# A change to a kernel

A Trainium2 kernel in raw Bass. Each change is traced through the code before it is run; then its result is given, and at the end why.

## The inputs

From the reference program:

~~~python
D_MODEL = 1024
BATCH = 1
SEQ = 1024
DEPTH = 1
N_MIXERS = 2
N_HGRN_LAYERS = (DEPTH + N_MIXERS - 1) // N_MIXERS
N_ATTN_LAYERS = (DEPTH - 1 + N_MIXERS - 1) // N_MIXERS
HGRN_HEAD_DIM = 128
HGRN_HEADS = D_MODEL // HGRN_HEAD_DIM
HGRN_CHUNK = 64
ATTN_HEADS = 16
ATTN_HEAD_DIM = D_MODEL // ATTN_HEADS
DILATED_GROUPS = ((128, 1), (512, 4), (2048, 16))
N_GROUPS = len(DILATED_GROUPS)
ATTN_BLOCK = 128
MLP_HIDDEN = 4 * D_MODEL
NORM_EPS = 1e-6
MIX_WIDTH = D_MODEL
CONV_WIDTH = MIX_WIDTH // 2
CONV_GROUPS = 8
CONV_K = 3
RET_WIDTH = MIX_WIDTH - CONV_WIDTH
RET_HEADS = 4
RET_HEAD_DIM = RET_WIDTH // RET_HEADS
RET_CHUNK = 128
ROPE_BASE = 10000.0
D_FF = 4 * D_MODEL
IN_COLS = 3 * CONV_WIDTH + 4 * RET_WIDTH
_drawn_inputs = setup_inputs
def setup_inputs(seed=0):
    out = dict(first_inputs(seed))
    for name, value in second_inputs(seed + 1).items():
        if name != "x":
            out[name + "_2"] = value
    return out
def setup_inputs(seed=0):
    import zlib
    import numpy as np
    out = dict(_drawn_inputs(seed))
    spreads = {}
    factors = {'hgrn_out_norm': 3.254, 'ret_norm_g_2': 3.215, 'norm_mlp': 2.721, 'conv_norm_g_2': 2.883}
    for name, (base, spread) in spreads.items():
        noise = np.random.default_rng([zlib.crc32(name.encode()), seed]).standard_normal(out[name].shape)
        drawn = base * np.exp(spread * noise) if base else spread * noise
        out[name] = __import__('jax').numpy.asarray(drawn.astype(out[name].dtype))
    for name, factor in factors.items():
        out[name] = (out[name] * factor).astype(out[name].dtype)
    return out
~~~

## The kernel

This version passes the check below. Parts that the changes do not touch are left out, as marked.

~~~python
from contextlib import ExitStack
import numpy as np
import concourse.bass as bass
from concourse import mybir
ALU = mybir.AluOpType
ACT = mybir.ActivationFunctionType
F32 = mybir.dt.float32
F32R = mybir.dt.float32r
U8 = mybir.dt.uint8
P = 128
D = 1024
S = 1024
KT = D // P
HALF = 512
NH = S // HALF
BLK = 128
NB = S // BLK
EPS = 1e-6
# ... lines 19 to 32 stand in the diff
PAIR_PRODUCTS = 6 * PAIRS
UP_PAIRS = FF // (2 * P)
MLP_PAIRS = [2 * UP_PAIRS - 1 + PAIRS * n for n in GROUPS]
GROUP_PAIRS = PAIRS + 4
X_WINO = 4
B12 = 7
SWAPPED = (T2, T3, T4)
PARKS = [n + 1 for n in GROUPS]
# ... lines 41 to 43 left out
U_MLP1 = U_OUT1 + KT
U_IN2 = U_MLP1 + MLP_UNITS[0]
U_G2 = U_IN2 + 3 * HEADS2
U_CONV = U_G2 + HEADS2
U_OUT2 = U_CONV + 3 * CONV_TILES
U_MLP2 = U_OUT2 + KT
UNITS = U_MLP2 + MLP_UNITS[1]
HG_ORDER = ("v", "L7", "L0", "k", "L1", "kv", "L2", "T", "L3", "o", "L4", "L5", "L6", "back")
HG_NEWER = ("L0", "L1", "L2", "L3", "L4", "L5", "L6")
HG_OLDER = tuple(x for x in HG_ORDER if x not in HG_NEWER)
# ... lines 54 to 61 left out
T_CONV = T_RET + len(RET_ORDER) * HEADS2
T_NORM3 = T_CONV + 2 * CONV_TILES
# ... lines 64 to 66 left out
def hgrn_step(n, name):
    order = HG_ORDER
    if isinstance(n, int):
        order = {1: HG_NEWER, HEADS1 + 1: HG_OLDER}.get(n, HG_ORDER)
# ... lines 71 to 98 left out
def build(nc, stream, x_t, gains, conv_w, lower_bound, head_rows, head_scalars, rope, ident_in, ones_in, masks_in, x_park, op_park, out_t):
    with ExitStack() as ctx:
# ... lines 101 to 111 left out
        def sem(name):
            return ctx.enter_context(nc.semaphore(name))
        KB = 1024
        at_x, at_r0, at_r1 = room(32 * KB), room(88 * KB), room(64 * KB)
        x_res = place("x_res", [P, KT, S], at=at_x)
# ... lines 117 to 120 left out
        w_hi = place("w_hi", [P, 2, KT, P], F32R)
        at_w_lo = room(8 * KB)
        w_lo = place("w_lo", [P, 2, KT, P], F32R, at=at_w_lo)
# ... lines 124 to 130 left out
        work = place("work", [P, 4, HALF], at=at_work)
# ... lines 132 to 135 left out
        sig = place("sig", [P, NH, HALF], at=at_sig)
        sq_sum_g = place("sq_sum_g", [P, NH, HALF], at=at_inv)
# ... lines 138 to 170 left out
        s12 = [place(f"w_s12_{slot}", [P, 4, P], at=at_w_lo + (slot * KT + 4) * P * 4) for slot in range(2)]
# ... lines 172 to 178 left out
        for op, m, half in ((B11, 4, 0), (T1, 4, 1), (B21, 6, 0), (B22, 6, 1)):
# ... lines 180 to 209 left out
        prod_ps = ctx.enter_context(nc.psum_tensor("prod_ps", [P, 4, HALF], F32))
        side_ps = ctx.enter_context(nc.psum_tensor("side_ps", [P, 2, S], F32))
        w_landed = [sem("w_landed0"), sem("w_landed1")]
# ... lines 213 to 218 left out
        high_made = sem("high_made")
        w_split = sem("w_split")
        tiles_used = sem("tiles_used")
        prod = sem("prod")
        evac = sem("evac")
# ... lines 224 to 231 left out
        w_sum = sem("w_sum")
# ... lines 233 to 259 left out
        sq_ready = sem("sq_ready")
        norm_sum = sem("norm_sum")
# ... lines 262 to 267 stand in the diff
        qk_ready = sem("qk_ready")
        level_mixed = sem("level_mixed")
# ... lines 270 to 285 left out
        near_banks = [banks[n] for n in (0, 1, 2, 3)]
        far_banks = [banks[n] for n in (4, 1, 5, 3)]
        bank_a, bank_b, bank_c = [banks[4], banks[2]], banks[5], banks[3]
        near_h = [stage[:, n] for n in range(4)]
        far_h = [op_raw[B21 + n // 2][:, n % 2] for n in range(4)]
        def plain_h(m):
            return [plain_raw[:, m + n % 2, (n // 2) * HALF:(n // 2 + 1) * HALF] for n in range(4)]
# ... lines 293 to 300 left out
            return stage[:, 0] if half else last_sq[:]
        early_product = side_ps[:, 0, HALF:S]
# ... lines 303 to 308 stand in the diff
        @block.sync
        def _(sp):
            def load_unit(u, slot):
                sp.dma_start(w_raw[:, slot], stream[bass.ds(u, 1)].rearrange("u p k m -> (u p) k m")
                             ).then_inc(w_landed[slot], 16)
            def load_units(first, end):
                with sp.Fori(first // 2, end // 2) as i:
                    for slot in range(2):
                        sp.wait_ge(w_split, i * 2 + (slot - 1))
                        load_unit(i * 2 + slot, slot)
            def load_first(u, part):
                ks = slice(part * KT // 4, (part + 1) * KT // 4)
                sp.dma_start(w_raw[:, u, ks], stream[u, :, ks]).then_inc(first_landed[u][part], 16)
# ... lines 322 to 346 left out
            def mlp(u_before, u0, index):
# ... lines 348 to 351 left out
                def fetch_behind(g, r, u, n):
                    if n < 2:
                        sp.wait_ge(up_prod, at(g, 14, 7 * (first_up + r) + (3, 5)[n]))
                    else:
                        sp.wait_ge(prod, at(g, 16, 2 * (u0 + u) + 4))
                    fetch_x(n)
# ... lines 358 to 392 left out
                sp.wait_ge(op_parked, 16 * len(SWAPPED) * (index + 1))
                groups, down = GROUPS[index], PLAIN_DOWN[index]
# ... lines 395 to 414 stand in the diff
                    tok = slice(half * HALF, (half + 1) * HALF)
                    sp.wait_ge(final_tile, half * KT + k + 1)
                    sp.dma_start(out_t[k, :, tok], x_res[:, k, tok]).then_inc(stored, 16)
            sp.wait_ge(stored, 16 * NH * KT)
        @block.gpsimd
        def _(pool):
            def split_unit(u, slot, slot_free=None):
                pool.wait_ge(w_landed[slot], (u - slot) * 8 + 16)
                if slot_free is not None:
                    pool.wait_ge(*slot_free)
                elif not (isinstance(u, int) and u < 2):
                    pool.wait_ge(prod, u * 2 - 2)
                pool.sem_inc(high_begun, 1)
                nc.gpsimd.tensor_copy(w_hi[:, slot], w_raw[:, slot]).then_inc(high_made, 1)
                pool.wait_ge(high_made, u + 1)
                for part in range(4):
                    ks = slice(part * KT // 4, (part + 1) * KT // 4)
                    low = nc.gpsimd.tensor_tensor(w_lo[:, slot, ks], w_raw[:, slot, ks],
                                                  w_hi[:, slot, ks].bitcast(F32), ALU.subtract)
                low.then_inc(w_split, 1)
            def split_after_late_start(u, slot, seen):
                pool.wait_ge(w_landed[slot], (u - slot) * 8 + 16)
                pool.wait_ge(tiles_used, seen)
                early, last = slice(0, KT - 1), slice(KT - 1, KT)
# ... lines 439 to 447 left out
            def split_units(first, end):
                with pool.Fori(first // 2, end // 2) as i:
                    for slot in range(2):
                        split_unit(i * 2 + slot, slot)
            def split_pair(u, slot, q):
                pool.wait_ge(w_landed[slot], (u - slot) * 8 + 16)
                def low(dst, src, high, highs):
                    pool.wait_ge(w_high, q * 4 + highs)
                    return nc.gpsimd.tensor_tensor(dst, src, high.bitcast(F32), ALU.subtract)
# ... lines 457 to 466 left out
            def split_upper(u, r):
                pool.wait_ge(w_landed[1], u * 8 + 8)
                pool.wait_ge(prod, u * 2 - 2)
                pool.sem_inc(high_begun, 1)
                nc.gpsimd.tensor_copy(w_hi[:, 1, 0:4], w_raw[:, 1, 0:4]).then_inc(upper_high, 1)
                pool.wait_ge(upper_high, r + 1)
                for ks in (slice(0, 2), slice(2, 4)):
                    low = nc.gpsimd.tensor_tensor(w_lo[:, 1, ks], w_raw[:, 1, ks], w_hi[:, 1, ks].bitcast(F32),
                                                  ALU.subtract)
                low.then_inc(upper_split, 1)
                nc.gpsimd.tensor_copy(w_hi[:, 1, 4:8], w_raw[:, 1, 4:8]).then_inc(high_made, 1)
                pool.wait_ge(high_made, u + 1)
                for ks in (slice(4, 6), slice(6, 8)):
                    low = nc.gpsimd.tensor_tensor(w_lo[:, 1, ks], w_raw[:, 1, ks], w_hi[:, 1, ks].bitcast(F32),
                                                  ALU.subtract)
                low.then_inc(w_split, 1)
            def split_both(u, q):
                def low(dst, src, high, highs):
                    pool.wait_ge(w_high, q * 4 + highs)
                    return nc.gpsimd.tensor_tensor(dst, src, high.bitcast(F32), ALU.subtract)
                for slot in range(2):
                    pool.wait_ge(w_landed[slot], u * 8 + 16)
                    for ks in (slice(0, 2), slice(2, 4)):
                        part = low(w_lo[:, slot, ks], w_raw[:, slot, ks], w_hi[:, slot, ks], 1 + slot)
                    part.then_inc(w_parts, 1)
# ... lines 492 to 500 stand in the diff
                        part = low(s34_lo[slot][:, ks], s34[slot][:, ks], more_hi[slot][:, ks], 5 + slot)
                    part.then_inc(w_parts, 1)
                for slot in range(2):
                    low(a22_lo[slot][:], w_raw[:, slot, 6:8], more_hi[slot][:, 4:6], 7 + slot).then_inc(w_split, 1)
                    pool.sem_inc(high_made, 1)
            def split_mlp(u0, index):
# ... lines 507 to 509 left out
                def group(g, q):
                    split_both(at(g, 8, u0 + 4), at(g, GROUP_PAIRS, q + 3))
                    for p in range(PAIRS):
                        split_pair(at(g, 8, u0 + 6 + p), p % 2, at(g, GROUP_PAIRS, q + 5 + p))
                    in_turn(at(g, 8, u0 + 10), at(g, GROUP_PAIRS, q + 9))
                q, groups, down = index * MLP_PAIRS[0], GROUPS[index], u0 + PLAIN_DOWN[index]
                split_pair(u0, 0, q)
                split_upper(u0 + 1, index)
                in_turn(u0 + 2, q + 1)
# ... lines 519 to 532 stand in the diff
                    pool.wait_ge(first_landed[u][part], 16)
                    high = nc.gpsimd.tensor_copy(w_hi[:, u, ks], w_raw[:, u, ks])
# ... lines 535 to 537 left out
                    else:
                        high.then_inc(high_made, 1)
                        pool.wait_ge(high_made, u + 1)
                    low = nc.gpsimd.tensor_tensor(w_lo[:, u, ks], w_raw[:, u, ks], w_hi[:, u, ks].bitcast(F32),
                                                  ALU.subtract)
                    low.then_inc(first_split[u] if part < 3 else w_split, 1)
            split_units(2, U_OUT1 + 2)
            split_after_late_start(U_OUT1 + 2, 0, 1)
# ... lines 546 to 552 stand in the diff
            split_mlp(U_MLP2, 1)
        @block.tensor
        def _(pe):
            def begin(u, slot, half):
                if half == 0:
                    pe.wait_ge(w_split, u + 1)
                if not (isinstance(u, int) and u < 2):
                    pe.wait_ge(evac, u * 2 + (half - 3))
            def tiles(slot, half, region, ks, count=None, into=None):
                into = prod_ps[:, 2 * slot + half] if into is None else into
                act = slice(half * HALF, (half + 1) * HALF)
                for k in ks:
                    if count is not None:
                        pe.wait_ge(*count(k, half))
                    w_h, w_l = w_hi[:, slot, k], w_lo[:, slot, k]
                    a_h, a_l = hi[region][:, k, act], lo[region][:, k, act]
                    nc.tensor.matmul(into, w_h, a_h, start=(k == 0), stop=False)
                    nc.tensor.matmul(into, w_h, a_l, start=False, stop=False)
                    last = nc.tensor.matmul(into, w_l, a_h, start=False, stop=(k == KT - 1))
                return last
            def product(u, slot, half, region, count=None, mid=None):
                begin(u, slot, half)
                tiles(slot, half, region, range(KT // 2), count)
                if mid is not None:
                    mid()
                tiles(slot, half, region, range(KT // 2, KT), count).then_inc(prod, 1)
# ... lines 579 to 590 left out
            def units(u0, pairs, region, first=0):
                with pe.Fori(first, pairs) as j:
                    for slot in range(2):
                        for half in range(NH):
                            product(j * 2 + (u0 + slot), slot, half, region)
# ... lines 596 to 781 left out
            def end_spread(half):
                t = T_NORM4 + 2 * half + 1
                if half == 0:
# ... lines 785 to 793 stand in the diff
                        if count is not None:
                            pe.wait_ge(*count(k, half))
                        at_w = 4 * (m % 2) + k
                        w_h, w_l = w_hi[:, m // 2 % 2, at_w], w_lo[:, m // 2 % 2, at_w]
                        a_h, a_l = hi[1][:, k, act], lo[1][:, k, act]
                        nc.tensor.matmul(into, w_h, a_h, start=k == 0, stop=False)
                        nc.tensor.matmul(into, w_h, a_l, start=False, stop=False)
# ... lines 801 to 810 stand in the diff
                    piece(n, range(WINO)).then_inc(prod, 1)
                pe.wait_ge(w_split, u + 1)
                pe.wait_ge(evac, 2 * u - 4)
                for n in (0, 2, 3):
                    piece(n, (0, 1), h_count)
                pe.wait_ge(evac, 2 * u - 2)
                piece(1, (0, 1), h_count)
                for n in range(4):
                    piece(n, (2,), h_count)
                for n in range(4):
# ... lines 821 to 826 stand in the diff
                whole(14)
                whole(15)
                end_sums(1)
                end_spread(1)
            def mlp(u0, index, before, h_before, t_norm, count, roots):
                first_group, first_up, first_pair = index * GROUPS[0], index * UP_PAIRS, index * MLP_PAIRS[0]
# ... lines 833 to 838 left out
                def first(g, p):
                    parts(g, 5 + p, 1)
                    if p == 0:
                        ready(g, B11)
                        pe.wait_ge(evac, at(g, 16, 2 * (u0 + 4)))
# ... lines 844 to 846 left out
                def fourth(g, p):
                    u = u0 + 6 + p
                    pe.wait_ge(w_split, at(g, 8, u + 1))
# ... lines 850 to 932 left out
                def up_pair(g, r, q, u, into, both_split=True, new=False, behind_down=False, fetched=False, in_last=None):
# ... lines 934 to 975 left out
                    pe.wait_ge(w_split, at(g, 8, u + 1))
                    half(b_u, 0, A22, T4, False, None).then_inc(prod, 2)
                    if in_last is not None:
                        in_last()
                    pe.wait_ge(w_split, at(g, 8, u + 2))
                    half(b_u, 1, A22, T4, False, None, 3).then_inc(prod, 2)
                def group(g):
                    up_pair(g, 2, 3, 4, near_banks, in_last=lambda: first(g, 0))
                    pairs(g)
                    up_pair(g, 3, 9, 10, far_banks, both_split=False, behind_down=True, fetched=True)
                first_up_pair(u0, near_banks, lambda: norm_sums(t_norm, count), lambda: norm_spread(t_norm + 1, roots))
                up_pair(0, 1, 1, 2, far_banks, both_split=False, new=True)
                groups, u = GROUPS[index], u0 + PLAIN_DOWN[index]
                with pe.Fori(0, groups - 1) as g:
                    group(g)
# ... lines 991 to 1013 stand in the diff
                if name == "v":
                    pe.wait_ge(v_t_ready, n + 1)
# ... lines 1016 to 1024 left out
            def ret_new(n, name):
# ... lines 1026 to 1029 left out
                    blocks_128(pair, lambda c: r_k[:, c * BLK:(c + 1) * BLK],
                               lambda c: r_q[:, c * BLK:(c + 1) * BLK])
                else:
# ... lines 1033 to 1038 stand in the diff
                    sums((T_NORM2 + n) % 2, total, chunks=half_chunks(half), finished=half == 1)
            def both_norms():
                pe.wait_ge(rms_paired, 1)
                norm_spread(T_NORM2 + 2, HEADS1 + 3, 1)
                spread((T_NORM2 + 3) % 2)
            def ret_iteration(n, par, first=False):
                u = n * 3 + U_IN2
# ... lines 1046 to 1093 left out
            for j in range(CONV_TILES):
                for part in range(3):
                    u = U_CONV + 3 * j + part
                    product(u, u % 2, 0, 0)
                    if j and part == 1:
                        conv_spread(j - 1)
                    product(u, u % 2, 1, 0, mid=(lambda: conv_sums(j - 1)) if j and part == 0 else None)
            late_start(U_OUT2, 1, by_tile_then_half(u_ready, 64),
# ... lines 1102 to 1108 stand in the diff
                return slice(half * HALF, (half + 1) * HALF)
            def bank(slot, half):
                return prod_ps[:, 2 * slot + half]
            def wait_prod(u, half):
                dve.wait_ge(prod, u * 2 + (half + 1))
# ... lines 1114 to 1118 left out
            def factor(t, chunks=slice(0, NB)):
                nc.vector.tensor_scalar(one_norm[:, chunks], done_step(t)[:, chunks], 1.0 / D, EPS,
                                        ALU.mult, ALU.add).then_inc(taken(t), 1)
# ... lines 1122 to 1127 left out
            def scaled(dst, u, slot, half, product=None):
                wait_prod(u, half)
                nc.vector.tensor_tensor(dst, bank(slot, half) if product is None else product, inv_rms[:, tokens(half)], ALU.mult
                                        ).then_inc(evac, 1)
# ... lines 1132 to 1134 left out
            def add_squares(half, slot, total, count):
                dve.wait_ge(sq_ready, count)
                return nc.vector.tensor_tensor(total[:, half], total[:, half], work[:, slot], ALU.add)
# ... lines 1138 to 1209 left out
            def hgrn_iteration(n, par):
# ... lines 1211 to 1260 left out
                def second(j):
# ... lines 1262 to 1264 left out
                    elif j >= 4:
                        dve.wait_ge(q_sig, n * 2 + (j - 3))
                        q = h_q[par][:, tokens(j - 4)]
                        last = nc.vector.scalar_tensor_tensor(q, q, float(P) ** -0.5, sig[:, j - 4],
# ... lines 1269 to 1286 left out
                if older:
# ... lines 1288 to 1290 left out
                    for c in range(1, NB - 1):
                        dve.drain()
                        last = nc.vector.scalar_tensor_tensor(
# ... lines 1294 to 1352 left out
            def advance(u0, make_operand, gain_row, high_before, sq_before, with_gain=False):
                dve.drain()
                nc.vector.memset(sq_sum[:], 0.0)
                if with_gain:
                    nc.vector.memset(sq_sum_g[:], 0.0)
                def finish(m, half, low_last=False):
                    n = 2 * m + half + 1
                    if make_operand and not low_last:
# ... lines 1361 to 1367 stand in the diff
                        low_part(x_res, m, half, 0, gain_row, high_before + n)
                for m in range(KT):
                    for half in range(NH):
# ... lines 1371 to 1373 left out
                        nc.vector.tensor_tensor(x_res[:, m, tokens(half)], bank(m % 2, half),
                                                x_res[:, m, tokens(half)], ALU.add).then_inc(evac, 1)
                        if m or half:
                            finish(*divmod(2 * m + half - 1, 2))
                if with_gain:
                    dve.drain()
                    dve.sem_inc(norm_sum, 1)
                finish(KT - 1, 1, with_gain)
                dve.drain()
                dve.sem_inc(norm_sum, 1)
            X_ORDER = (B11, T1, B21, B22, T2, T3, T4)
            def weight_sums(landed, slot_free, slot):
                dve.wait_ge(w_landed[slot], landed)
# ... lines 1387 to 1400 left out
            def advance_to_mlp(u0, index, gain_row, high_before, sq_before, t_norm, reload=False):
# ... lines 1402 to 1411 left out
                def low(op):
                    dve.wait_ge(x_high, index * 7 + X_ORDER.index(op) + 1)
                    nc.vector.tensor_tensor(xop_lo[op][:], xop_raw[op][:], xop_hi[op][:].bitcast(F32), ALU.subtract
                                            ).then_inc(u_ready, 2 if op == T4 else 1)
# ... lines 1416 to 1453 left out
                for n, (op, other) in enumerate(((T2, T1), (T3, B12))):
                    dve.wait_ge(x_parked[n], 16 * (index * PARKS[0] + 1))
                    for kk in range(2):
                        part = nc.vector.scalar_tensor_tensor(
# ... lines 1458 to 1467 left out
            def mlp(u0, index, h_before, t_norm, finish):
# ... lines 1469 to 1471 left out
                def low(op, g):
                    dve.wait_ge(s_high, at(g, 7, 7 * first_group + H_ORDER.index(op) + 1))
                    src = stage_b11 if op == B11 else op_raw[op][:]
                    nc.vector.tensor_tensor(op_lo[op][:], src, op_hi[op][:].bitcast(F32), ALU.subtract
                                            ).then_inc(s_ready, 1)
# ... lines 1477 to 1490 left out
                def finish_up(g, r, u, b, h, before22=nothing, before12=nothing, before21=nothing, before11=nothing,
                              start=False):
                    b_u, b_v, b_w, b_z = b
                    c11, c21, c12, c22 = h
                    u += u0
                    def wait_up(n):
                        dve.wait_ge(up_prod, at(g, 14, 7 * (first_up + r) + n))
                    def end_c12():
                        nc.vector.tensor_tensor(c12, b_v, c21, ALU.add)
                        dve.drain()
                        relu(c12, c12, 1).then_inc(evac, 2)
                    def end_c21():
                        dve.wait_ge(up_copied, at(g, 8, 4 * (first_up + r) + 4))
                        nc.vector.tensor_tensor(c21, c21, inv_ps[:, tokens(0)], ALU.mult).then_inc(evac, 2)
                    before11()
                    wait_up(4)
                    nc.vector.tensor_tensor(c12, b_w, c12, ALU.add)
                    if start:
                        dve.wait_ge(side_done, t_norm + 2)
                    dve.drain()
                    relu(c11, c12, 0).then_inc(h_made, 1)
                    wait_up(5)
                    nc.vector.tensor_tensor(c22, b_u, c22, ALU.add).then_inc(up_taken, 1)
                    before22()
                    dve.drain()
                    if start:
                        wait_up(6)
                        nc.vector.tensor_tensor(c22, b_z, c22, ALU.add)
                        dve.drain()
                    relu(c22, c22, 1).then_inc(h_made, 1)
                    before12()
                    wait_up(7)
                    end_c12()
                    before21()
                    end_c21()
# ... lines 1526 to 1536 left out
                def sums_behind(g, r, u, slot):
                    return lambda: sums(g, u + slot, slot, behind_p6(g, r))
                def more_sums_behind(g, r):
                    for slot in range(2):
                        more_weight_sums(slot, behind_p3(g, r))
                def near_phase(g):
# ... lines 1543 to 1553 left out
                    def before21():
# ... lines 1555 to 1557 left out
                    finish_up(g, 2, 4, near_banks, near_h, lambda: low(B22, g), before21=before21,
                              before11=sums_behind(g, 2, 6, 0))
# ... lines 1560 to 1588 left out
                def far_phase(g):
# ... lines 1590 to 1593 left out
                    finish_up(g, 3, 10, far_banks, far_h, sums_behind(g, 3, 12, 1),
                              before21=lambda: more_sums_behind(g, 3), before11=sums_behind(g, 3, 12, 0))
# ... lines 1596 to 1606 left out
                groups = GROUPS[index]
# ... lines 1608 to 1612 left out
                g = groups - 1
# ... lines 1614 to 1616 left out
                def plain_lows(m, h):
                    for n, (k, half) in enumerate(PLAIN_ORDER[2 * m:2 * m + 4]):
                        dve.wait_ge(h_high, h_before + 2 * m + n + 1)
# ... lines 1620 to 1641 stand in the diff
            nc.vector.tensor_scalar(tok_rms[:, 0, :, 0], done_step(t)[:, 0:NB], 1.0 / D, EPS,
                                    ALU.mult, ALU.add).then_inc(taken(t), 1)
# ... lines 1644 to 1681 left out
            def ret_states(n):
# ... lines 1683 to 1685 left out
                for c in range(1, NB - 1):
                    dve.drain()
                    last = nc.vector.scalar_tensor_tensor(
# ... lines 1689 to 1830 left out
            def last_advance(u0):
# ... lines 1832 to 1841 left out
                def add(n):
# ... lines 1843 to 1870 left out
                add(first_half + 2)
                take(first_half + 3)
                finals(0, range(3, 4))
                add(first_half + 3)
                half_summed()
                finals(0, range(4, 6))
# ... lines 1877 to 1883 stand in the diff
            act.dma_start(lb[:, 0], lower_bound).then_inc(params_in, 16)
            act.dma_start(cw[:], conv_w).then_inc(params_in, 16)
            act.dma_start(r_c1[:], head_scalars).then_inc(params_in, 16)
            def tokens(half):
                return slice(half * HALF, (half + 1) * HALF)
            act.wait_ge(warm, 1)
            nc.scalar.activation(sig[:, 1, 0:8], sig[:, 0, 0:8], ACT.Square)
# ... lines 1891 to 1894 left out
            def first_square(n):
                if n >= 4:
                    act.wait_ge(sq_added, n - 3)
                nc.scalar.activation(work[:, n % 4], x_in[:, n % KT, tokens(n // KT)], ACT.Square).then_inc(sq_ready, 1)
# ... lines 1899 to 2047 left out
            def advance(u0, make_operand, gain_row, with_gain=False):
                for m in range(KT):
                    for half in range(NH):
                        act.wait_ge(evac, 2 * (u0 + m) + half + 1)
                        if make_operand:
                            high_part(x_res, m, half, gain_row)
                        slot = 2 * ((half + 1) % 2)
# ... lines 2055 to 2061 stand in the diff
            def high_s12(slot, sums_made):
                act.wait_ge(w_sum, sums_made)
                nc.scalar.activation(w_hi[:, slot, 4:8], s12[slot][:], ACT.Copy).then_inc(w_high, 1)
            def high_s34(slot, sums_made):
                act.wait_ge(w_sum, sums_made)
                nc.scalar.activation(more_hi[slot][:, 0:4], s34[slot][:], ACT.Copy).then_inc(w_high, 1)
            def high_a22(slot):
                nc.scalar.activation(more_hi[slot][:, 4:6], w_raw[:, slot, 6:8], ACT.Copy).then_inc(w_high, 1)
            def weight_highs(landed, slot_free, slot, sums_before, fourth=None):
                act.wait_ge(w_landed[slot], landed)
                act.wait_ge(prod, slot_free)
# ... lines 2073 to 2114 left out
            def mlp(u0, index, count, finish):
# ... lines 2116 to 2122 left out
                def copy(g, r, n, dst, src):
                    act.wait_ge(up_prod, at(g, 14, 7 * (first_up + r) + n))
                    nc.scalar.activation(dst, src, ACT.Copy).then_inc(up_copied, 1)
                def relu_copy(g, r, u, h, b):
                    act.wait_ge(prod, at(g, 16, 2 * (u0 + u) + 4))
                    nc.scalar.activation(h[1], b[0], ACT.Relu).then_inc(up_copied, 1)
                def first_copies(g, r, b, h):
                    copy(g, r, 1, h[2], b[0])
                    copy(g, r, 2, h[3], b[1])
                def squares_early(g, r, h, then=None):
                    for n, at_h in enumerate((0, 3)):
                        act.wait_ge(h_made, at(g, 4, 2 * (first_up + r) + n + 1))
# ... lines 2135 to 2141 stand in the diff
                        then(2)
                    if between is not None:
                        between()
# ... lines 2145 to 2152 stand in the diff
                        then(3)
                def landed(g, u, slot):
                    act.wait_ge(w_landed[slot], at(g, 64, (u0 + u - slot) * 8 + 16))
                def unit_free(g, u):
                    act.wait_ge(prod, at(g, 16, 2 * (u0 + u) - 2))
# ... lines 2158 to 2161 left out
                def fourth_done(g, p):
                    act.wait_ge(down_prod, at(g, PAIR_PRODUCTS, first_group * PAIR_PRODUCTS + pair_index(p, "P4")))
# ... lines 2164 to 2172 left out
                def both_first_highs(g, r, q, u):
                    up_done(g, r, 4)
                    for slot in range(2):
                        landed(g, u + slot, slot)
                        high_raw(slot)
                    for slot in range(2):
                        high_s12(slot, summed(g, q, 1 + slot))
                def both_last_highs(g, q, u):
                    for slot in range(2):
                        high_s34(slot, summed(g, q, 3 + slot))
                    for slot in range(2):
                        unit_free(g, u + slot)
                        high_a22(slot)
# ... lines 2186 to 2264 left out
                squares_late(0, 0, 0, near_h, near_banks, between=far_first_unit,
                             behind=lambda: copy(-1, 3, 1, far_h[2], far_banks[0]))
                far_phase(-1)
                groups = GROUPS[index]
                with act.Fori(0, groups - 1) as g:
                    near_phase(g)
                    far_phase(g)
                g = groups - 1
                near_phase(g)
                def plain_high(n, h):
# ... lines 2275 to 2310 stand in the diff
            act.dma_start(r_c[:], head_rows).then_inc(ret_consts_in, 16)
            act.dma_start(r_cos[:], rope[0]).then_inc(ret_consts_in, 16)
# ... lines 2313 to 2338 left out
            roots = HEADS1 + HEADS2 + CONV_TILES + 3
# ... lines 2340 to 2347 left out
def pair_index(p, name):
    first = ("P1", "P5", "P6", "P2", "P3")
    later = ("P1", "P5", "P4 of last", "P6", "P2", "P3")
# ... lines 2351 to 2375 left out
    half = P // 2
# ... lines 2377 to 2380 left out
def unit(w, row, col):
    return w[row:row + D, col:col + P].reshape(KT, P, P).transpose(1, 0, 2)
def by_tile(v):
    return np.asarray(v).reshape(-1, P).T
def kernel(**inputs):
# ... lines 2386 to 2390 left out
    blocks = [(a["hgrn_w_in"][0], 0, part * D + h * P) for h in range(HEADS1) for part in (2, 1, 0)]
# ... lines 2392 to 2396 left out
    def upper_unit(w, row, col):
        block = w[row:row + X_WINO * P, col:col + 2 * P]
        return block.reshape(X_WINO, P, 2, P).transpose(1, 2, 0, 3).reshape(P, KT, P)
    def mlp_units(w1, w2, index):
        def up_pair(tile):
            return [pair_unit(w1, row * P, tile * P) for row in (0, X_WINO)]
        units = [pair_unit(w1, 0, 0), upper_unit(w1, X_WINO * P, 0)] + up_pair(2)
        groups = GROUPS[index]
        for g in range(groups):
            tile = (g + 1) * WINO
# ... lines 2407 to 2418 stand in the diff
    blocks += [(a["w_in_2"], 0, part * conv + j * P) for j in range(CONV_TILES) for part in (1, 2, 0)]
    w_out_2 = np.concatenate([a["w_out_2"][conv:], a["w_out_2"][:conv]])
    blocks += [(w_out_2, 0, m * P) for m in range(KT)]
    blocks[after_mlp:] = [unit(*block) for block in blocks[after_mlp:]]
    blocks += mlp_units(a["w_up_2"], a["w_down_2"], 1)
    for n, block in enumerate(blocks):
# ... lines 2425 to 2455 left out
~~~

## The check

Each version is built for the chip and then run in the instruction-level simulator with its race detector on. The run must end, and the outputs must be finite and agree with the reference within bounds. A version can fail by a data race, a semaphore race, a deadlock, NaN or inf, wrong values, a read of memory that it has not written, or a refusal by the build. The simulator fills memory that was never written with NaN and refuses most reads of bytes that still belong to an earlier tile.

## Change 1, to the kernel above

~~~diff
--- before.py
+++ after.py
@@ -19,14 +19,14 @@
 FF = 4 * D
 WINO = 4
 WINO_K = WINO * P
-GROUPS = (6, 7)
+GROUPS = (7, 7)
 PAIRS = KT // 2
 HEADS1 = D // P
 HEADS2 = 4
 CONV_TILES = 4
 CONV_GROUP = 64
 LEVELS = 8
-PLAIN_DOWN = (4 + 8 * GROUPS[0] + 4, 4 + 8 * GROUPS[1])
+PLAIN_DOWN = [4 + 8 * n for n in GROUPS]
 MLP_UNITS = (PLAIN_DOWN[0] + KT, PLAIN_DOWN[1] + PAIRS)
 B11, T1, B21, B22, T3, T2, T4 = range(7)
 A11, A12, S1, S2, S3, S4, A22 = range(7)
@@ -262,6 +262,7 @@
         var_ready = sem("var_ready")
         root_ready = sem("root_ready")
         sq_added = sem("sq_added")
+        gained_added = sem("gained_added")
         h_high = sem("h_high")
         h_ready = sem("h_ready")
         q_sig, gates, g_sig = sem("q_sig"), sem("gates"), sem("g_sig")
@@ -303,6 +304,7 @@
         WARM_PRODUCTS = 2
         def half_chunks(half):
             return range(half * NB // 2, (half + 1) * NB // 2)
+        TILE_ORDER = [(m, half) for m in range(KT) for half in range(NH)]
         LAST_ORDER = [(m, half) for m in range(KT - 4) for half in range(NH)]
         LAST_ORDER += [(m, half) for half in range(NH) for m in range(KT - 4, KT)]
         block = ctx.enter_context(nc.Block())
@@ -395,20 +397,17 @@
                 with sp.Fori(0, groups - 1) as g:
                     group(g)
                 group(groups - 1)
-                for n in range(2 if index else -2, 4 if index else 2):
+                for n in range(2, 4):
                     load_next(u0 + down + n, n % 2)
                 for n in range(len(SWAPPED)):
-                    if index:
-                        fetch_behind(groups - 1, 3, 10, n)
-                    else:
-                        fetch_behind(groups, 3, 6, n)
+                    fetch_behind(groups - 1, 3, 10, n)
             for k in range(KT):
                 u = U_OUT1 + k
                 sp.wait_ge(w_split, u - 1)
                 load_unit(u, u % 2)
                 sp.dma_start(x_res[:, k], x_t[k]).then_inc(x_again[k], 16)
             mlp(U_OUT1, U_MLP1, 0)
-            load_units(U_MLP1 + PLAIN_DOWN[0] + 2, U_MLP2)
+            load_units(U_IN2, U_MLP2)
             mlp(U_OUT2, U_MLP2, 1)
             for half in range(NH):
                 for k in range(KT):
@@ -492,9 +491,7 @@
                 for n in range(2):
                     for slot in range(2):
                         ks = slice(4 + 2 * n, 6 + 2 * n)
-                        if n:
-                            pool.wait_ge(w_sum, q * 2 + 3 + slot)
-                        low(w_lo[:, slot, ks], s12[slot][:, 2 * n:2 * n + 2], w_hi[:, slot, ks], 3 + slot
+                        low(w_lo[:, slot, ks], s12[slot][:, 2 * n:2 * n + 2], w_hi[:, slot, ks], 3 + 2 * n + slot
                             ).then_inc(w_parts, 1)
                 for slot in range(2):
                     for ks in (slice(0, 2), slice(2, 4)):
@@ -519,14 +516,33 @@
                 with pool.Fori(0, groups - 1) as g:
                     group(g, q)
                 group(groups - 1, q)
-                if not index:
-                    split_both(down - 4, q + MLP_PAIRS[0] - 4)
-                    split_both(down - 2, q + MLP_PAIRS[0] - 2)
                 for slot in range(2):
                     split_unit(down + slot, slot, (up_prod, 7 * ((index + 1) * UP_PAIRS - 1) + 4))
                 if index:
                     for j in range(2, PAIRS):
                         split_unit(down + j, j % 2, (prod, 2 * down + 4 * (j - 1)))
+                    return
+                def add_gained(m):
+                    pool.wait_ge(sq_ready, 32 + 4 * m + 4)
+                    if m:
+                        pool.wait_ge(gained_added, m)
+                    nc.gpsimd.tensor_tensor(sq_sum_g[:, 1], sq_sum_g[:, 1], sig[:, m % 2], ALU.add
+                                            ).then_inc(gained_added, 1)
+                add_gained(0)
+                split_unit(down + 2, 0, (prod, 2 * down + 4))
+                add_gained(1)
+                add_gained(2)
+                split_unit(down + 3, 1, (prod, 2 * down + 8))
+                pool.sem_inc(w_split, PAIRS)
+                pool.sem_inc(high_made, PAIRS)
+                for slot in range(2):
+                    pool.sem_inc(w_landed[slot], 16 * PAIRS // 2)
+                add_gained(3)
+                add_gained(4)
+                split_unit(U_IN2, 0, (prod, 2 * down + 12))
+                for m in range(5, KT):
+                    add_gained(m)
+                split_unit(U_IN2 + 1, 1)
             for u in range(2):
                 for part in range(4):
                     ks = slice(part * KT // 4, (part + 1) * KT // 4)
@@ -546,7 +562,7 @@
             split_after_late_start(U_OUT1 + 3, 1, 2)
             split_units(U_OUT1 + 4, U_MLP1)
             split_mlp(U_MLP1, 0)
-            split_units(U_MLP1 + PLAIN_DOWN[0] + 2, U_OUT2 + 2)
+            split_units(U_IN2 + 2, U_OUT2 + 2)
             split_after_late_start(U_OUT2 + 2, 0, 3)
             split_after_late_start(U_OUT2 + 3, 1, 4)
             split_units(U_OUT2 + 4, U_MLP2)
@@ -785,9 +801,9 @@
                     all_taken(t)
                 pe.wait_ge(root_ready, HEADS1 + HEADS2 + CONV_TILES + 5 + half)
                 spread(t % 2, chunks=half_chunks(half))
-            def last_down(u, h_count):
+            def last_down(u, h_count, order):
                 def piece(n, ks, count=None):
-                    m, half = LAST_ORDER[n]
+                    m, half = order[n]
                     act = slice(half * HALF, (half + 1) * HALF)
                     into = prod_ps[:, 2 * (m % 2) + half]
                     for k in ks:
@@ -801,10 +817,10 @@
                         mm = nc.tensor.matmul(into, w_l, a_h, start=False, stop=k == WINO - 1)
                     return mm
                 def bank_of(n):
-                    m, half = LAST_ORDER[n]
+                    m, half = order[n]
                     return m % 2, half
                 def whole(n):
-                    m, half = LAST_ORDER[n]
+                    m, half = order[n]
                     pe.wait_ge(w_split, u + m // 2 + 1)
                     ahead = [p for p in range(n) if bank_of(p) == bank_of(n)][-1]
                     pe.wait_ge(evac, 2 * u + ahead + 1)
@@ -821,6 +837,10 @@
                     piece(n, (3,), h_count).then_inc(prod, 1)
                 for n in range(4, 13):
                     whole(n)
+                if order is not LAST_ORDER:
+                    for n in range(13, 16):
+                        whole(n)
+                    return
                 end_sums(0)
                 whole(13)
                 end_spread(0)
@@ -991,23 +1011,7 @@
                 group(groups - 1)
                 def h_count(k, half):
                     return h_ready, h_before + PLAIN_ORDER.index((k, half)) + 1
-                if index:
-                    return last_down(u, h_count)
-                up_pair(groups, 2, 3, 4, near_banks)
-                up_pair(groups, 3, 5, 6, far_banks)
-                pe.wait_ge(w_split, u + 1)
-                pe.wait_ge(evac, 2 * u - 4)
-                early, late = range(KT - 2), range(KT - 2, KT)
-                tiles(0, 0, 1, early, h_count)
-                pe.wait_ge(w_split, u + 2)
-                tiles(1, 0, 1, early)
-                pe.wait_ge(evac, 2 * u - 2)
-                tiles(0, 1, 1, early, h_count)
-                tiles(0, 0, 1, late, h_count).then_inc(prod, 1)
-                tiles(0, 1, 1, late, h_count).then_inc(prod, 1)
-                tiles(1, 0, 1, late).then_inc(prod, 1)
-                product(u + 1, 1, 1, 1)
-                units(u, KT // 2, 1, 1)
+                last_down(u, h_count, LAST_ORDER if index else TILE_ORDER)
             mlp(U_MLP1, 0, 32, 0, T_NORM1, 2, HEADS1 + 2)
             def ret_old(n, name):
                 pair = all_taken(ret_step(n, name))
@@ -1033,6 +1037,8 @@
                     turn(pair, r_k)
             def both_sums(half):
                 pe.wait_ge(norm_sum, 3 + half)
+                if half:
+                    pe.wait_ge(gained_added, KT)
                 for n, total in enumerate((flat_sum, flat_sum_g)):
                     if half == 0:
                         pair_free(T_NORM2 + n)
@@ -1102,7 +1108,7 @@
                        [[], [lambda: conv_sums(CONV_TILES - 1)], [lambda: conv_spread(CONV_TILES - 1)], []])
             units(U_OUT2, KT // 2, 1, 1)
             roots = HEADS1 + HEADS2 + CONV_TILES + 3
-            mlp(U_MLP2, 1, 80, 2 * KT, T_NORM3, 5, roots + 1)
+            mlp(U_MLP2, 1, 80, 2 * WINO, T_NORM3, 5, roots + 1)
         @block.vector
         def _(dve):
             def tokens(half):
@@ -1361,7 +1367,8 @@
                         low_part(x_res, m, half, 0, gain_row, high_before + n)
                     if with_gain:
                         add_squares(half, 2 * (n % 2), sq_sum, sq_before + 2 * n - 1)
-                        add_squares(half, 2 * (n % 2) + 1, sq_sum_g, sq_before + 2 * n)
+                        if half == 0:
+                            add_squares(half, 2 * (n % 2) + 1, sq_sum_g, sq_before + 2 * n)
                     else:
                         add_squares(half, 2 * (n % 2), sq_sum, sq_before + n)
                     if make_operand and low_last:
@@ -1620,22 +1627,10 @@
                         nc.vector.tensor_tensor(lo[1][:, k, tokens(half)], h[2 * half + k - m],
                                                 hi[1][:, k, tokens(half)].bitcast(F32), ALU.subtract
                                                 ).then_inc(h_ready, 1)
-                if index:
-                    finish_up(g, 3, 10, far_banks, plain_h(2), before11=lambda: plain_lows(0, near_h))
-                else:
-                    finish_up(g, 3, 10, far_banks, plain_h(2), sums_behind(g, 3, 12, 1),
-                              before21=lambda: more_sums_behind(groups - 1, 3), before11=sums_behind(g, 3, 12, 0))
-                    plain_lows(0, near_h)
-                    plain_lows(2, plain_h(2))
-                    g = groups
-                    finish_up(g, 2, 4, near_banks, plain_h(4), sums_behind(g, 2, 6, 1),
-                              before21=lambda: more_sums_behind(g, 2), before11=sums_behind(g, 2, 6, 0))
-                    plain_lows(4, plain_h(4))
-                    finish_up(g, 3, 6, far_banks, plain_h(6))
+                finish_up(g, 3, 10, far_banks, plain_h(2), before11=lambda: plain_lows(0, near_h))
                 dve.drain()
                 dve.sem_inc(taken(t_norm + 1), 1)
-                m = 2 if index else 6
-                plain_lows(m, plain_h(m))
+                plain_lows(2, plain_h(2))
                 finish(u0 + PLAIN_DOWN[index])
             mlp(U_MLP1, 0, 0, T_NORM1, lambda u: advance(u, True, G_END1_MIX2, 48, 32, with_gain=True))
             t = T_NORM2
@@ -1877,7 +1872,7 @@
                 factor(T_NORM4 + 2, tokens_of[1])
                 finals(0, range(6, KT))
                 finals(1, range(KT))
-            mlp(U_MLP2, 1, 2 * KT, T_NORM3, last_advance)
+            mlp(U_MLP2, 1, 2 * WINO, T_NORM3, last_advance)
         @block.scalar
         def _(act):
             act.dma_start(gain[:, 0:8], gains).then_inc(gains_in, 16)
@@ -2055,7 +2050,10 @@
                         nc.scalar.activation(work[:, slot], x_res[:, m, tokens(half)], ACT.Square
                                              ).then_inc(sq_ready, 1)
                         if with_gain:
-                            nc.scalar.activation(work[:, slot + 1], x_res[:, m, tokens(half)], ACT.Square,
+                            if half and m >= 2:
+                                act.wait_ge(gained_added, m - 1)
+                            into = sig[:, m % 2] if half else work[:, slot + 1]
+                            nc.scalar.activation(into, x_res[:, m, tokens(half)], ACT.Square,
                                                  scale=gain[:, G_END1, m:m + 1]).then_inc(sq_ready, 1)
             def high_raw(slot):
                 nc.scalar.activation(w_hi[:, slot, 0:4], w_raw[:, slot, 0:4], ACT.Copy).then_inc(w_high, 1)
@@ -2135,7 +2133,7 @@
                         nc.scalar.activation(h[at_h], h[at_h], ACT.Square).then_inc(h_sq, 1)
                         if then is not None:
                             then(n)
-                def squares_late(g, r, u, h, b, then=None, between=None, behind=None, later=None):
+                def squares_late(g, r, u, h, b, then=None, between=None, behind=None):
                     act.wait_ge(evac, at(g, 16, 2 * (u0 + u) + 2))
                     nc.scalar.activation(h[2], h[2], ACT.Square).then_inc(h_sq, 1)
                     if then is not None:
@@ -2145,8 +2143,6 @@
                     relu_copy(g, r, u, h, b)
                     if behind is not None:
                         behind()
-                    if later is not None:
-                        later()
                     act.wait_ge(evac, at(g, 16, 2 * (u0 + u) + 4))
                     nc.scalar.activation(h[1], h[1], ACT.Square).then_inc(h_sq, 1)
                     if then is not None:
@@ -2275,36 +2271,21 @@
                     m = n // 4 * 2
                     k, half = PLAIN_ORDER[n]
                     nc.scalar.activation(hi[1][:, k, tokens(half)], h[2 * half + k - m], ACT.Copy).then_inc(h_high, 1)
-                def plain_phase(m, g, r, u, b, next_weights, next_copy=None):
+                def plain_phase(m, g, r, u, b):
                     h = plain_h(m)
                     def then(n):
                         act.drain()
                         plain_high(2 * m + n, h)
-                    if m == 2:
-                        first_copies(g, r, b, h)
-                        fourth_done(g, 3)
-                        high_a22(1)
-                        act.drain()
-                        for n in range(4):
-                            plain_high(n, near_h)
-                    else:
-                        copy(g, r, 2, h[3], b[1])
+                    first_copies(g, r, b, h)
+                    fourth_done(g, 3)
+                    high_a22(1)
+                    act.drain()
+                    for n in range(4):
+                        plain_high(n, near_h)
                     copy(g, r, 3, h[1], b[0])
-                    if next_weights is None:
-                        squares_early(g, r, h, then)
-                        squares_late(g, r, u, h, b, then)
-                    else:
-                        both_first_highs(g, r, *next_weights)
-                        squares_early(g, r, h, then)
-                        squares_late(g, r, u, h, b, then, None, next_copy, lambda: both_last_highs(g, *next_weights))
-                if index:
-                    plain_phase(2, g, 3, 10, far_banks, None)
-                else:
-                    plain_phase(2, g, 3, 10, far_banks, (11, 12),
-                                lambda: copy(groups, 2, 1, plain_h(4)[2], near_banks[0]))
-                    g = groups
-                    plain_phase(4, g, 2, 4, near_banks, (5, 6), lambda: copy(g, 3, 1, plain_h(6)[2], far_banks[0]))
-                    plain_phase(6, g, 3, 6, far_banks, None)
+                    squares_early(g, r, h, then)
+                    squares_late(g, r, u, h, b, then)
+                plain_phase(2, g, 3, 10, far_banks)
                 finish(u0 + PLAIN_DOWN[index])
             mlp(U_MLP1, 0, HEADS1 + 2, lambda u: advance(u, True, G_END1_MIX2, True))
             act.wait_ge(prod, 2 * U_IN2)
@@ -2407,12 +2388,10 @@
             units += up_pair(tile)
             units += [pair_unit(w2, g * WINO_K, 2 * p * P) for p in range(PAIRS)]
             units += up_pair(tile + 2)
-        if index:
-            return units + [upper_unit(w2, groups * WINO_K, 2 * p * P) for p in range(PAIRS)]
-        units += up_pair(FF // P - 4) + up_pair(FF // P - 2)
-        return units + [unit(w2, groups * WINO_K, m * P) for m in range(KT)]
+        return units + [upper_unit(w2, groups * WINO_K, 2 * p * P) for p in range(PAIRS)]
     blocks = [unit(*block) for block in blocks]
     blocks += mlp_units(a["mlp_w1"][0], a["mlp_w2"][0], 0)
+    blocks += [np.zeros((P, KT, P), np.float32)] * (KT - PAIRS)
     after_mlp = len(blocks)
     blocks += [(a["w_in_2"], 0, 3 * conv + part * HEADS2 * P + h * P) for h in range(HEADS2) for part in range(3)]
     blocks += [(a["w_in_2"], 0, 3 * conv + 3 * HEADS2 * P + h * P) for h in range(HEADS2)]
~~~

### Trace

1. Inventory, in diff order.
- Constants: GROUPS[0] goes 6 to 7, PLAIN_DOWN[0] becomes 60, MLP_UNITS[0] becomes 68.
- New semaphore `gained_added`; new `TILE_ORDER`.
- SP: the tail of mlp 0 loads down units 2 and 3, then `load_units(U_IN2, U_MLP2)`.
- Pool `split_both`: a `w_sum` wait is replaced by a later `w_high` count.
- Pool `split_mlp`: the two last `split_both` go; `add_gained`, reordered splits and bare `sem_inc` on `w_split`, `high_made`, `w_landed` come in. `split_units` now starts at U_IN2+2.
- PE: `last_down` takes an order and serves both MLPs; `both_sums` waits on `gained_added`; h_before becomes 2*WINO.
- DVE: half 1 of `sq_sum_g` is no longer added there; the tail phases go.
- ACT: gained squares of half 1 go to `sig[:, m % 2]`; the tail phases go.
- Host: upper units for both MLPs, then four zero blocks.

2. Unit arithmetic. `units` holds 4 + 7*8 + 4 = 64 blocks, and `KT - PAIRS` adds 4, giving 68 = MLP_UNITS[0]. `after_mlp` is taken after the padding, so later blocks are still converted by `unit(*block)`. 68 is even, so slot parity holds. Row `groups * WINO_K` = 3584 plus 512 ends at 4096 = FF. The host side agrees.

3. Up pairs: 2 + 2*7 = 16 = UP_PAIRS = 4096/256. Pool's release for down units uses `7 * ((index + 1) * UP_PAIRS - 1) + 4`, unchanged in form. Plain lows for index 0 are now m = 0 and m = 2, four each, so 8 increments of `h_ready`. The second MLP starts from 2*WINO = 8 on PE and DVE. These match.

4. `split_both`: does dropping `w_sum >= q*2+3+slot` open an overwrite? `s12[slot]` lies inside `w_lo` at chunk 4, so writing `w_lo[:, slot, 6:8]` overwrites s12[2:4], which DVE's second sums read. The wait is now `w_high` 5+slot. ACT makes that count in `high_s34(slot, summed(g, q, 3 + slot))`, after its own `w_sum` wait. The order survives through ACT. The body of `summed` is left out. ACT's `high_s34` does not wait on this Pool write in the printed lines, so no cycle shows.

5. `last_down` with TILE_ORDER. The first eight entries equal LAST_ORDER's. For n = 4, tile (2,0), bank (0,0), ahead = 0, wait evac 2u+1. For n = 12, tile (6,0), ahead = 8, wait evac 2u+9 and `w_split >= u+4`. For n = 15, ahead = 11. DVE's `advance` goes m then half, adding one evac each. Sixteen products leave prod = 2u+16 = 2*U_IN2, since u+8 = U_IN2.

6. Gained squares. ACT adds two to `sq_ready` per tile half, so after (m,1) the count is 32+4m+4, exactly `add_gained(m)`'s wait. For m=0 it is 36, for m=3 it is 48, for m=7 it is 64. The memset of `sq_sum_g` precedes the DVE add whose evac ACT awaited, so Pool is behind it. Pool adds into half 1 only; DVE adds into half 0 only. ACT rewrites `sig[:, m%2]` at m=2 after `gained_added >= 1`, and at m=7 after 6. Pool orders its own chain by `gained_added >= m`. PE reads half 1 only behind `gained_added >= 8`. Both inputs and the output are fp32 SBUF, legal for Pool. Whether another tensor shares `at_sig` in this span is left out.

7. Deadlock on Pool? With d = U_MLP1+60: add_gained(0) needs products 0 and 1, in unit d. Split d+2 waits prod 2d+4. add_gained(2) needs products up to 5, in unit d+1. Split d+3 waits prod 2d+8, unit d+1 finished. add_gained(4) needs product 9, in unit d+2, already split. Split of U_IN2 waits 2d+12, unit d+2 finished. m = 5..7 need unit d+3. U_IN2+1 waits 2*U_IN2. There is no cycle.

8. Bare increments. After split d+3 stands `pool.sem_inc(w_split, PAIRS)`. The total is U_MLP1+64+4 = U_IN2, as later waits want. But what orders it after the split? `split_unit` ends with four `tensor_tensor` into `w_lo`, the last carrying `low.then_inc(w_split, 1)`, and nothing waits for it. There is no drain. The Trainium skill's PSUM page says that a semaphore operation is a sequencer instruction, and that the sequencer waits only for earlier ones to be dispatched; a standalone completion signal needs a drain. DVE in this kernel follows that, with `dve.drain()` before `dve.sem_inc(norm_sum, 1)`.

9. Values: after split d+2, `w_split` = U_MLP1+63. From there two increments are unordered: +1 at completion of the last low, +4 from the sequencer. If +4 comes first the count is U_MLP1+67.
PE's `whole(12)` waits `w_split >= u+4` = U_MLP1+64. Either increment satisfies it. Its other wait, evac 2u+9, concerns tile (4,0) and says nothing about Pool's split of d+3. PE may then read `w_lo[:, 1]` while Pool still writes it. Typical timing hides this: Pool starts at prod 2d+8 and PE has four tiles to run first. No wait enforces that, though.

10. The other bare increments. `high_made` is safe: Pool has waited `high_made >= u+1` before the lows. `w_landed` has no printed intermediate reader: SP may begin U_IN2's DMA once `w_split >= U_IN2-1`, concurrent with the +32, but Pool's wait `U_IN2*8+16` needs the full sum of both. SP's load into raw slot 0 at 67 requires at least 63 real counts, so split d+2 is over. Slot 1's load requires 68, which includes the real low. Only PE's wait is ambiguous.

11. Weighing. Counts, values and progress agree, so wrong numbers or a hang look unlikely. The fault is the `w_split` wait of unit d+3, which two unordered increments can meet; the unordered read of `w_lo` is its consequence. A semaphore race is the forecast. The doubt is whether the checker treats a bare increment on Pool as following the engine's last completion, and the unseen tenants of `at_sig`.

Verdict before the run: it fails with a semaphore race (chance of passing: 41 in 100).

### Result

The version failed with a semaphore race.

~~~text
SemaphoreRace: PE (I-5859) waits for semaphore $116 w_split >= 104, which can be met by Pool (I-1295) (incremented it to 104) and also by Pool (I-1296) (incremented it to 108): on hardware the wait may pass after either.
~~~

## Trying a fix

Steps 8 and 9 found it: 104 is PE's `whole(12)` threshold, I-1295 the last low's increment, I-1296 `pool.sem_inc(w_split, PAIRS)`. Pool must wait for 104 before adding four. The `w_landed` additions move ahead of it, since 108 releases loads raising the same counts.

~~~diff
--- before.py
+++ after.py
@@ -534,8 +534,9 @@
                 add_gained(2)
                 split_unit(down + 3, 1, (prod, 2 * down + 8))
-                pool.sem_inc(w_split, PAIRS)
                 pool.sem_inc(high_made, PAIRS)
                 for slot in range(2):
                     pool.sem_inc(w_landed[slot], 16 * PAIRS // 2)
+                pool.wait_ge(w_split, down + PAIRS)
+                pool.sem_inc(w_split, PAIRS)
                 add_gained(3)
                 add_gained(4)
~~~

With `down` at 100, the wait is for 104, which only the last low can complete. The addition to 108 then follows it, so it is safe for PE's wait. Pool waits only for its own issued work, so no cycle arises, and all totals stay. SP's loads into the raw slots now follow the `w_landed` additions. The left-out users of `at_sig`, `at_inv` and `high_begun` may still hide a second fault. Chance of passing: 77 in 100.

The patched version passed the check.

The run confirms that waiting for 104 before the bare `pool.sem_inc(w_split, PAIRS)` closes the race; the patched version was not run on a chip. It cures the fault. The move of the `w_landed` additions was not tested alone, so the need for it is not proven. Pool gives up issuing later work while the last low still runs. A drain in place of the wait, as DVE uses before `norm_sum`, would likely also do.

## Why change 1 failed

The deciding rule is in the Trainium skill's PSUM page: a sequencer-only semaphore operation waits for earlier instructions to be dispatched, not completed. Before the change the first MLP's units from down + 2 to down + 7 were real ones split by `split_units`, and each unit's last low alone raised `w_split`, so no bare increment could overtake it. A chip could be harmed: PE could read `w_lo[:, 1]` while Pool still writes it, though four tiles in between probably hide this on most runs (not run).

The trace in hindsight. Steps 8 and 9 decided it, and both hold. Step 7 has one false detail: "m = 5..7 need unit d+3". `add_gained(5)` needs product 11, tile (5, 1), in unit d+2; of these, m = 6 and 7 need unit d+3. Its finding of no cycle stands. Step 4 left the body of `summed` open and step 6 the tenants of `at_sig`; the patched version keeps both, and the check objects to neither. The doubt in step 11, whether the checker orders a bare increment behind the engine's last completion, is settled by the message: it does not.

To carry over. When a change adds a bare semaphore increment behind an engine instruction that increments the same semaphore on completion, look for a wait whose threshold either one can meet. Check that the bare increment is ordered after the completion increment, for instance by a wait for its count or a drain on the issuing engine, or that it is ordered after the wait itself.
